# A change to a kernel

A Trainium2 kernel in raw Bass. Each change is traced through the code before it is run; then its result is given, and at the end why.

## The inputs

From the reference program:

~~~python
D_MODEL = 1024
BATCH = 1
SEQ = 256
DEPTH = 2
N_MEM = 256
HEAD_DIM = 64
MIX_WIDTH = D_MODEL
MEM_HEADS = 4
MEM_WIDTH = MEM_HEADS * HEAD_DIM
MAIN_WIDTH = MIX_WIDTH - MEM_WIDTH
SB_HEADS = MAIN_WIDTH // HEAD_DIM
CONV_WIDTH = 3
D_FF = -(-8 * D_MODEL // (3 * 256)) * 256
N_A_LAYERS = DEPTH // 2
N_B_LAYERS = DEPTH - N_A_LAYERS
BLOCK_Q = 128
EPS = 1e-6
DEPTH_2 = 1
GRID_W = 64
CTX_LEN = 256
N_MOD = 6
SGU_WIDTH = 1024
SGU_CHUNK = 128
SGU_GROUPS = 8
SGU_GROUP_DIM = SGU_WIDTH // SGU_GROUPS
GLA_HEADS = 4
GLA_KEY_DIM = D_MODEL // 2
GLA_VAL_DIM = D_MODEL
GLA_HEAD_K = GLA_KEY_DIM // GLA_HEADS
GLA_HEAD_V = GLA_VAL_DIM // GLA_HEADS
GLA_RANK = 16
GLA_GATE_NORMALIZER = 16.0
GLA_CHUNK = 64
D_FF_2 = 2816
CONV_K = 3
IN_SPLITS = (SGU_WIDTH, SGU_WIDTH, GLA_KEY_DIM, GLA_VAL_DIM, D_MODEL, D_MODEL, GLA_KEY_DIM, GLA_VAL_DIM, 2 * GLA_RANK)
D_IN = sum(IN_SPLITS)
OFF_KVG = sum(IN_SPLITS[:6])
_drawn_inputs = setup_inputs
def setup_inputs(seed=0):
    out = dict(first_inputs(seed))
    for name, value in second_inputs(seed + 1).items():
        if name != "x":
            out[name + "_2"] = value
    return out
def setup_inputs(seed=0):
    import zlib
    import numpy as np
    out = dict(_drawn_inputs(seed))
    spreads = {}
    factors = {'kv_norm': 17.176,
     'ffn_norm': 3.302,
     'mem_norm': 8.0,
     'final_norm': 2.761,
     'ctx_2': 3.027,
     'c_ctx_2': 4.365,
     'b_ada_2': 5.273,
     'sgu_ln_g_2': 26.73,
     'sgu_ln_b_2': 200.0,
     'sgu_b_2': 13.506,
     'gla_w2_2': 3.039,
     'gla_b2_2': 8.0,
     'gla_norm_g_2': 15.176,
     'ffn_conv_b_2': 64.0,
     'norm2_g_2': 5.302}
    for name, (base, spread) in spreads.items():
        noise = np.random.default_rng([zlib.crc32(name.encode()), seed]).standard_normal(out[name].shape)
        drawn = base * np.exp(spread * noise) if base else spread * noise
        out[name] = __import__('jax').numpy.asarray(drawn.astype(out[name].dtype))
    for name, factor in factors.items():
        out[name] = (out[name] * factor).astype(out[name].dtype)
    return out
~~~

## The kernel

This version passes the check below. Parts that the changes do not touch are left out, as marked.

~~~python
from contextlib import ExitStack
from itertools import chain
import numpy as np
import concourse.bass as bass
from concourse import mybir
P = 128
D = 1024
KC = D // P
T = 256
TT = T // P
FF = 2816
FC = FF // P
HD = 64
# ... lines 14 to 17 left out
NMOD = 48
GH = 4
GCH = 64
# ... lines 21 to 26 stand in the diff
F32 = mybir.dt.float32
F32R = mybir.dt.float32r
U32 = mybir.dt.uint32
# ... lines 30 to 39 left out
AT, N_SLOTS = {}, 0
for _name, _n in STAGES:
    AT[_name] = N_SLOTS
# ... lines 43 to 61 left out
def bank_of(n):
    first, cycle = max((AT[stage], cycle) for stage, cycle in BANK_CYCLES.items() if AT[stage] <= n)
    return cycle[(n - first) % len(cycle)]
# ... lines 65 to 75 left out
VEC_AT, VEC_N = {}, 0
# ... lines 77 to 99 left out
        self.nc, self.ctx, self.table = nc, ctx, table
# ... lines 101 to 106 left out
    def mark(self, name, *index, by=1):
        sem = SEMAPHORE.get(name, name)
        self.count[sem] = self.count.get(sem, 0) + by
        assert (name, *index) not in self.value, (name, index)
        self.value[(name, *index)] = self.count[sem]
        return self.sem(name), by
    def past(self, name, *index):
        return self.sem(name), self.table[(name, *index)] if self.table else 1
class Pace:
    def __init__(self):
        self.at = 1
# ... lines 118 to 127 left out
class Side:
    def __init__(self, *tasks):
        self.tasks = list(tasks)
    def step(self, times=1):
        for _ in range(times):
            while self.tasks:
                if next(self.tasks[0], "end") != "end":
                    break
                self.tasks.pop(0)
    def finish(self):
        while self.tasks:
            self.step()
def lo_by(n):
    return "lo_pool" if n % 2 and n >= AT["ffn2"] + RING else "lo_dve"
def norm_low(tag, k):
    return ("norm_lo_dve", tag, k)
# ... lines 144 to 146 left out
def build(nc, table, stream, vec, xT, memT, ctxT, c_rows, sq_consts, masks, scan_mask, sgu_bc, sgu_wT, gla_w2, out):
    pe, act, dve, pool, sp = nc.tensor, nc.scalar, nc.vector, nc.gpsimd, nc.sync
    with ExitStack() as ctx:
        def sb(name, shape, dt=F32):
            return ctx.enter_context(nc.sbuf_tensor(name, shape, dt))
        signals = Signals(nc, ctx, table)
        mark, past = signals.mark, signals.past
# ... lines 154 to 160 left out
        RS = sb("RS", [P, 2, T])
        G = [(sb(f"G_hi{i}", [P, T], F32R), sb(f"G_lo{i}", [P, T], F32R)) for i in range(2)]
        GF = sb("GF", [P, T])
        consts = sb("consts", [P, 3 * P])
        mask_sb = sb("mask_sb", [P, 3, P], U32)
        scan_m = sb("scan_m", [P, T])
        V = sb("V", [P, VEC_N])
        MOD = sb("MOD", [P, NMOD, 2])
        GS = sb("GS", [P, 3, KC])
        CROW = sb("CROW", [P, D])
# ... lines 171 to 180 stand in the diff
        def area(at, *shape):
            n = int(np.prod(shape))
            assert at + n <= 24832
            v = ARENA[:, at:at + n]
# ... lines 185 to 189 left out
        PS = ctx.enter_context(nc.psum_tensor("PS", [P, 8, 512], F32))
# ... lines 191 to 214 left out
        VB = [area(12288, TT, D), area(2048, TT, D)]
        QB, QD = area(1024, GH, T), area(14336, 2, GH, T)
# ... lines 217 to 223 stand in the diff
        KDT = SQ[:].rearrange("p c (a t) -> p (c a) t", a=2)
        RS4 = QD[:, 0]
        DEC = small[:, 32:64].rearrange("p (d h n) -> p d h n", d=2, h=GH)
        IMGS = area(0, 2, ROWS + 2, COLS + 2)
# ... lines 228 to 234 stand in the diff
        SH1, SC1, G1, SH2, SC2, G2 = (lambda c, b=0, k=k: MOD[:, 8 * k + c, b:b + 1] for k in range(6))
        def state(m, i):
            return ST[m][:, i] if m < GN - 1 else ST_LAST[i]
# ... lines 238 to 254 left out
        def sync_program():
# ... lines 256 to 258 left out
            for i, (kind, n) in enumerate(LOADS):
# ... lines 260 to 266 left out
                if (kind, n) == ("slot", AT["a_c"]):
                    sp.dma_start(CROW[:], c_rows[:, 0]).then_inc(*mark("c_in", 0, by=16))
# ... lines 269 to 274 left out
            for half in range(2):
                cs = slice(4 * half, 4 * half + 4)
                sp.wait_ge(*past("final", 4 * half + 3))
                sp.dma_start(out[:, cs], OUT[:, cs]).then_inc(*mark("stored", half, by=16))
            sp.wait_ge(*past("stored", 1))
        def pe_program():
# ... lines 281 to 321 left out
            def project(stage, count, h, release, side=None, ready=None, steps=1, order=range(KC)):
                assert n == AT[stage], (stage, n)
                for i in range(count):
                    b = bank_of(n)
                    claim(b)
                    tall(PS[:, b, 0:T], h, ready if i == 0 else None, order=order)
                    emptied[b] = [release(i)]
                    if side:
                        side.step(steps)
# ... lines 331 to 430 left out
            def ffn(l, tail=None):
                gate_up(l, 0, [("h_lo", l, k) for k in range(KC)], within=lambda: residual_sum(l))
                gate_up(l, 1)
                for j in range(2, FC):
                    beside = tail if j >= FC - 6 else None
                    gate_up(l, j, side=beside)
                    down(l, j - 2)
                    if beside:
                        beside.step()
                down(l, FC - 2)
                down(l, FC - 1)
# ... lines 442 to 486 left out
            def block1_end():
# ... lines 488 to 491 left out
                for k in range(KC):
                    if k % 2 == 0:
                        pe.wait_ge(*past("sq", "final", k // 2))
                    row = 32 * (k % 4)
                    last = mm(PS[row:row + 32, 4, 0:T], PAIR[:, k], SQ[:, k], k < 4, k >= 4)
                last.then_inc(*mark("quarters", "final"))
                yield from pace.to(6)
                pe.wait_ge(*past("quartered", "final"))
                for i in range(2):
                    last = mm(PS[:, 4 + i, 0:T], HALVES[:, i], RS[:, 0])
                last.then_inc(*mark("sum", "final"))
                emptied[4] = [("rs_ln", "final")]
                emptied[5] = [("norm_square",)]
            def log_decays(s, pace):
# ... lines 506 to 516 stand in the diff
            def transpose_kd(s, kd, pace, steps):
                for d in range(2):
                    yield from pace.to(steps[d])
# ... lines 520 to 631 left out
            def launch_norms():
# ... lines 633 to 639 left out
                pe.wait_ge(*past("rs", "mem0"))
# ... lines 641 to 670 left out
            side = Side(memory_attention(1), both(stick_schedule(stick_group, lambda: kept), stick_outputs()))
            project("b_q", MC, H, lambda i: ("q", i), side, None, 2)
            kv_ready = [norm_low("kv", k) for k in range(KC)]
            for i in range(MC):
                b = bank_of(n)
                claim(b)
                tall(PS[:, b, 0:T], Y, kv_ready if i == 0 else None)
                emptied[b] = [("k", i)]
                kept += 1
# ... lines 680 to 686 stand in the diff
            project("w_o1", KC, H, lambda i: ("added", 1, i), None, y_ready, order=(0, 1, 2, 3, 6, 7, 4, 5))
            ffn(1)
            side = Side(block1_end())
            side.step()
            project_tokens("ctx_v0", 512, CX, (0, 1), ("vb", 0, 0), side, 2)
# ... lines 692 to 698 stand in the diff
            project_tokens("v1", 512, H2, (2, 3), ("vb", 1, 1), side)
            side.finish()
            side = Side(linear_attention())
            project("u", KC, H2, lambda i: ("u", i), side)
            project_tokens("vs0", 512, H2, (0, 1), ("vsb", 0), side)
            project_tokens("vs1", 512, H2, (2, 3), ("vsb", 1), side)
            project("r", KC, H2, lambda i: ("r", i), side)
            project("ga", KC, H2, lambda i: ("ga", i), side)
# ... lines 707 to 730 left out
        def act_program():
# ... lines 732 to 734 left out
            def fill():
                nonlocal n
                if n >= N_SLOTS:
                    return
                at = raw_of("slot", n)
                act.wait_ge(*past(f"loaded{at}", "slot", n))
                if n >= RING:
                    act.wait_ge(*past("used", n - RING))
                act.activation(w_hi[n % RING][:], raw[at][:], ACT.Copy).then_inc(*mark("hi", n))
                n += 1
            def squares(tag, src, ready, at=SQ):
                for c in range(0, KC, 2):
                    if ready:
                        act.wait_ge(*past(*ready[c // 2]))
                    act.activation(at[:, c:c + 2], src[:, c:c + 2], ACT.Square).then_inc(*mark("sq", tag, c // 2))
            def power(tag, dst, src, scale, ready):
                act.wait_ge(*past(*ready))
                act.activation(dst, src, ACT.Ln, bias=EPS_COL, scale=scale).then_inc(*mark("rs_ln", tag))
                act.wait_ge(*past("rs_ln", tag))
                act.activation(dst, dst, ACT.Exp, scale=-0.5).then_inc(*mark("rs", tag))
            def copy_quarters(tag, b=4):
                act.wait_ge(*past("quarters", tag))
                act.activation(RS_OF[tag], PS[:, b, 0:T], ACT.Copy).then_inc(*mark("quartered", tag))
# ... lines 758 to 762 left out
            def norm_his(tag, dst, shift=None, via=SQ):
                for c in range(KC + 1):
                    if c:
                        k = c - 1
                        act.wait_ge(*past("norm", tag, k))
                        if shift is None:
                            act.activation(dst[0][:, k], via[:, k], ACT.Copy).then_inc(*mark("norm_hi", tag, k))
                        else:
                            act.activation(dst[0][:, k], via[:, k], ACT.Identity,
                                           bias=shift(k)).then_inc(*mark("norm_hi", tag, k))
# ... lines 773 to 784 left out
            def project(stage, count, evac, side=None, steps=1, then=None):
                for i in range(count):
                    evac(i, AT[stage] + i)
                    if then and i == count - 1:
                        then(i)
                    fill()
                    if then and i != count - 1:
                        then(i)
                    if side:
                        side.step(steps)
            def copied(dst, name, *index):
                def evac(i, s):
                    act.wait_ge(*past("used", s))
                    act.activation(dst[:, i], PS[:, bank_of(s), 0:T], ACT.Copy).then_inc(*mark(name, *index, i))
                return evac
# ... lines 800 to 806 stand in the diff
            def project_tokens(stage, width, dst, banks, name, index, side, steps=1):
                parts = KC * width // D
                for part in range(parts):
                    if part == parts - 1:
                        act.wait_ge(*past("used", AT[stage] + part))
                        act.activation(dst, PS[:, banks[0]:banks[1] + 1, 0:width],
                                       ACT.Copy).then_inc(*mark(name, *index))
                    fill()
                    side.step(steps)
            def memory_attention(l):
# ... lines 817 to 819 left out
                for h in range(MEMH):
# ... lines 821 to 824 left out
                    for t in range(TT):
                        i = 2 * h + t
                        act.activation(EX[:, i], PS[:, bs[h], t * T:(t + 1) * T], ACT.Exp, bias=nmx[:, i:i + 1],
                                       scale=HD ** -0.5, accum_out=sm[:, i:i + 1]).then_inc(*mark("ma_exp", l, i))
                for h in range(MEMH):
# ... lines 830 to 832 left out
                    act.activation(PT[:, h], PS[:, bs[h]], ACT.Copy).then_inc(*mark("ma_pt", l, h))
                for c in range(2):
                    yield from pace.to(10 + l + c)
                    act.wait_ge(*past("ma_out", l, c))
                    act.activation(Y_MEM[l][0][:, MC + c], PS[:, 4 + c, 0:T],
                                   ACT.Copy).then_inc(*mark("ma_hi", l, c))
                yield from pace.to(12 + l)
            def residual_square(l, into=None, g=None):
                def then(i):
                    act.wait_ge(*past("added", l, i))
                    act.activation(SQ[:, i], X[:, i], ACT.Square).then_inc(*mark("res_sq", l, i))
                    if into is not None:
                        act.activation(into[0][:, i], X[:, i], ACT.Copy, scale=g(i)).then_inc(*mark("h_hi", l, i))
                return then
            def hidden(l, j):
# ... lines 848 to 850 left out
                act.activation(G[j % 2][0][:], up_product(j), ACT.Copy).then_inc(*mark("g_hi", l, j))
            def context_silu():
                act.wait_ge(*past("c_in", 1))
                act.activation(CROW[:], CROW[:], ACT.Silu).then_inc(*mark("c_silu", 0))
                act.activation(CTX_ROW, CTX_ROW, ACT.Silu).then_inc(*mark("c_silu", 1))
            def ffn(l, tail=None):
                for j in range(FC):
                    beside = tail if j >= FC - 6 else None
                    act.wait_ge(*past("gate", l, j))
                    act.activation(GF[:], GF[:], ACT.Silu).then_inc(*mark("silu", l, j))
                    if j == 0:
                        hidden(l, j)
                    fill()
                    if beside:
                        beside.step()
                    fill()
                    if j == 0 and l == 0:
                        context_silu()
                    if beside:
                        beside.step()
                    if j:
                        hidden(l, j)
                    if j > 1:
                        fill()
                    if beside:
                        beside.step()
                fill()
            def stick_group(g):
# ... lines 879 to 883 left out
                act.activation(LN[:, hs], PS[:, 4:6, 0:NB], ACT.Abs, scale=HD ** -0.5).then_inc(*mark("z_abs", g))
                act.wait_ge(*past("z_abs", g))
                act.activation(LN[:, hs], LN[:, hs], ACT.Exp, scale=-1.0).then_inc(*mark("z_exp", g))
                act.wait_ge(*past("z_exp", g))
                act.activation(LN[:, hs], LN[:, hs], ACT.Ln, bias=1.0).then_inc(*mark("softplus", g))
                yield from nothing(3)
                act.wait_ge(*past("log_a", g))
                act.activation(ZS[:, hs], ZS[:, hs], ACT.Exp).then_inc(*mark("a", g))
                yield
            def stick_outputs():
                pace = Pace()
                for c in range(1, MC, 2):
                    yield from pace.to(14 + c)
                    act.wait_ge(*past("so", c))
                    act.activation(H[0][:, c - 1:c + 1], PS[:, 2 + c // 2].rearrange("p (c t) -> p c t", c=2),
                                   ACT.Copy).then_inc(*mark("so_hi", c // 2))
            def context_rms():
# ... lines 901 to 907 left out
                inverse_rms("ctx", b=5)
            def block1_end():
                pace = Pace()
                squares("final", X, [("x_add", 1, c) for c in range(KC // 2)])
                yield from pace.to(4)
                act.wait_ge(*past("quarters", "final"))
# ... lines 914 to 924 stand in the diff
                act.wait_ge(*past("rs_ln", "norm1"))
# ... lines 926 to 931 stand in the diff
                    act.wait_ge(*past("decay_z", s, d))
                    for hh in range(GH):
                        act.activation(tmp[:, d, hh], PS[:, 4 + 2 * d + hh // 2, (hh % 2) * T:(hh % 2 + 1) * T],
                                       ACT.Abs, bias=gain("gla_b2", d * GH + hh)).then_inc(*mark("decay_abs", s, d, hh))
                    act.wait_ge(*past("decay_abs", s, d, GH - 1))
                    act.activation(tmp[:, d], tmp[:, d], ACT.Exp, scale=-1.0).then_inc(*mark("decay_exp", s, d))
                    act.wait_ge(*past("decay_exp", s, d))
                    act.activation(tmp[:, d], tmp[:, d], ACT.Ln, bias=1.0).then_inc(*mark("decay_ln", s, d))
            def kept_decay(s, d, kd):
                act.wait_ge(*past("decay_left", s, d))
                act.activation(kd[:, d], kd[:, d], ACT.Exp, scale=1.0 / 16).then_inc(*mark("kd_exp", s, d))
            def transposed_kd(s, pace, steps):
                for d in range(2):
                    yield from pace.to(steps[d])
                    act.wait_ge(*past("kd_turned", s, d))
                    act.activation(KDT[:, 8 * d:8 * d + 8],
                                   PS[:, 4 + 2 * d:6 + 2 * d].rearrange("p b (i t) -> p (b i) t", i=4),
                                   ACT.Copy).then_inc(*mark("kdt", s, d))
            def context_states():
# ... lines 951 to 956 left out
                for i in range(2):
                    yield from pace.to(16 + i)
                    act.wait_ge(*past("ctx_state", i))
                    act.activation(ST[0][:, 4 * i:4 * i + 4],
                                   PS[:, 4 + 2 * i:6 + 2 * i].rearrange("p b (i v) -> p (b i) v", i=2),
                                   ACT.Copy).then_inc(*mark("st0", i))
# ... lines 963 to 974 left out
            def spatial_high(c):
                act.wait_ge(*past("sg_gated", c // 2))
                act.activation(Y2[0][:, c - 1:c + 1], UB[:, c - 1:c + 1], ACT.Copy).then_inc(*mark("sg_hi", c // 2))
            def linear_attention():
                pace = Pace()
                yield from log_decays(1, KI, pace)
                for d in range(2):
                    yield from pace.to(5 + 3 * d)
                    act.wait_ge(*past("scan", 1, d, GH - 1))
                    act.activation(QD[:, d], LA[:, d], ACT.Exp, scale=1.0 / 16).then_inc(*mark("q_exp", d))
                    act.activation(KI[:, d], LA[:, d], ACT.Exp, scale=-1.0 / 16).then_inc(*mark("k_exp", d))
# ... lines 986 to 988 left out
                    act.activation(DEC[:, d].rearrange("p h n -> p (h n)"), b4[:, :, e], ACT.Exp,
                                   scale=1.0 / 16).then_inc(*mark("dec", d))
# ... lines 991 to 1028 left out
            for half in range(2):
                act.wait_ge(*past(f"mem_half{half}"))
                for k in range(4 * half, 4 * half + 4):
                    act.activation(Y[0][:, k], MEM[:, k], ACT.Copy,
                                   scale=gain("mem_norm", k)).then_inc(*mark("norm_hi", "mem0", k))
# ... lines 1034 to 1049 left out
            act.wait_ge(*past("used", AT["mem_v0"] + 1))
            act.wait_ge(*past("rs_cols"))
            for t in range(TT):
                act.activation(VM[0][:, t], PS[:, 6 + t, 0:256], ACT.Copy,
                               scale=RS_COLS[:, t:t + 1]).then_inc(*mark("vm0", t))
            fill()
            def conv_first(i):
                act.wait_ge(*past("cu", i))
                act.activation(CV[:, i], CU[:, i, 0:T], ACT.Copy,
                               scale=gain("conv", i)).then_inc(*mark("conv0", i))
            def gated_hi(i):
                act.wait_ge(*past("gated", i))
                act.activation(Y[0][:, i], CV[:, i], ACT.Copy).then_inc(*mark("gated_hi", i))
# ... lines 1063 to 1098 left out
            project("ctx_lr", 1, keep_lr(0), side)
            project("ctx_k", GH, copied(KB[0], "kb", 0), side)
            side.finish()
            act.wait_ge(*past("so", MC - 1))
            act.dma_start(SB, sgu_bc).then_inc(*mark("late_in", 0, by=16))
            act.dma_start(WS, sgu_wT).then_inc(*mark("late_in", 1, by=16))
# ... lines 1105 to 1111 stand in the diff
            fill()
            project_tokens("ctx_v0", 512, VB[0][:, :, 0:512], (0, 1), "vb", (0, 0), side, 2)
            project_tokens("ctx_v1", 512, VB[0][:, :, 512:1024], (2, 3), "vb", (0, 1), side, 2)
            side.finish()
            side = Side(context_states())
            project("lr", 1, keep_lr(1), side)
# ... lines 1118 to 1131 left out
            def merged_hi(i):
                act.wait_ge(*past("merged", i))
                act.activation(Y2[0][:, i], GB[:, i], ACT.Copy).then_inc(*mark("merged_hi", i))
# ... lines 1135 to 1139 left out
            def conv_gate(j):
# ... lines 1141 to 1144 left out
                act.activation(IMGS[:, j % 2, 1:ROWS + 1, 1:COLS + 1], img, ACT.Copy).then_inc(*mark("img", j))
                act.activation(conv_sum(j), img, ACT.Identity, bias=gain("fconv_b", j),
                               scale=gain("fconv", j + 4 * FC)).then_inc(*mark("conv_mid", j))
# ... lines 1148 to 1170 left out
        def dve_program():
            n = 0
            def fill():
                nonlocal n
                if n < N_SLOTS and lo_by(n) == "lo_dve":
                    dve.wait_ge(*past("hi", n))
                    dve.tensor_tensor(w_lo[n % RING][:], raw[raw_of("slot", n)][:], w_hi[n % RING][:],
                                      ALU.subtract).then_inc(*mark("lo_dve", n))
                for a in MODS_AFTER.get(n, ()):
                    modulation(a)
                n += 1
            def modulation(a):
                at = raw_of("mod", a)
# ... lines 1184 to 1196 left out
                if a % KC == KC - 1:
                    k, both = a // KC, 2 if a < CTX_MODS else 1
                    group, at = slice(KC * k, KC * k + KC), VEC_AT["b_ada"] + KC * k
# ... lines 1200 to 1236 left out
            def ahead(count, side, steps=1):
                for _ in range(count):
                    side.step(steps)
                    fill()
            def project(stage, count, evac, side=None, then=None):
                for i in range(count):
                    evac(i, AT[stage] + i)
                    if then and i == count - 1:
                        then(i)
                    fill()
                    if then and i != count - 1:
                        then(i)
                    if side:
                        side.step()
# ... lines 1251 to 1298 left out
            def ffn(l, tail=None):
                dve.wait_ge(*past("rs", f"res{l}"))
                for j in range(FC):
                    side = tail if j >= FC - 6 else None
                    p = j % 2
                    dve.wait_ge(*past("used", gate_slot(l, j)))
                    if j:
                        dve.wait_ge(*past("hidden", l, j - 1))
                    dve.tensor_tensor(GF[:], PS[:, 2 * p, 0:T], RS[:, 0], ALU.mult).then_inc(*mark("gate", l, j))
                    if j:
                        fill()
                    if side:
                        side.step()
                    dve.wait_ge(*past("used", up_slot(l, j)))
                    dve.wait_ge(*past("silu_rs", l, j))
                    dve.tensor_tensor(up_product(j), PS[:, 2 * p + 1, 0:T], GF[:],
                                      ALU.mult).then_inc(*mark("hidden", l, j))
                    if j:
                        fill()
                    if side:
                        side.step()
                    hidden_low(l, j)
                    if j == 0:
                        fill()
                        fill()
                    if j > 1:
                        fill()
                    if side:
                        side.step()
                fill()
            def add_down(l, scale=None):
                for b in range(KC // 2):
# ... lines 1331 to 1334 left out
                    two = slice(2 * b, 2 * b + 2)
# ... lines 1336 to 1374 left out
            def stick_outputs():
                pace = Pace()
                for c in range(1, MC, 2):
                    yield from pace.to(14 + c)
                    dve.wait_ge(*past("so_hi", c // 2))
                    dve.tensor_tensor(H[1][:, c - 1:c + 1], PS[:, 2 + c // 2].rearrange("p (c t) -> p c t", c=2),
                                      H[0][:, c - 1:c + 1], ALU.subtract).then_inc(*mark("so_lo", c // 2))
            def scaled_gain(i, k, b, name):
# ... lines 1383 to 1388 stand in the diff
                yield from norms("kv", X, lambda c: gain("kv", c), ("mix1", RS[:, 0]), Y)
            def memory_norm():
                dve.wait_ge(*past("mem_in"))
                yield from norms("mem1", MEM, lambda c: gain("mem_norm", c), ("mem0", RS[:, 1]), Y,
                                 via=MEM)
            def context_norm():
                dve.wait_ge(*past("mod", 1))
                scaled_gain(0, 1, 1, "norm1")
                scaled_gain(1, 1, 0, "norm1")
                dve.wait_ge(*past("gs", 1))
                f = VEC_AT["final"]
                dve.tensor_tensor(GS[:, 1], GS[:, 1], V[:, f:f + KC], ALU.mult).then_inc(*mark("gs_final"))
                yield from norms("ctx", CTX, lambda c: GS[:, 0, c:c + 1], ("ctx", RS_OF["ctx"]), CX,
                                 lambda c: SH1(c, 1), CTX)
            def pair_weights():
                f = VEC_AT["final"]
# ... lines 1405 to 1410 stand in the diff
            def block1_end():
                pace = Pace()
                add_down(1)
                yield from pace.to(6)
                dve.wait_ge(*past("sum", "final"))
                dve.wait_ge(*past("rs_square", "final"))
                dve.tensor_tensor(RS[:, 1], PS[:, 5, 0:T], RS[:, 1], ALU.mult).then_inc(*mark("norm_square"))
                dve.wait_ge(*past("rs", "norm1"))
                dve.tensor_tensor(RS[:, 1], RS[:, 0], RS[:, 1], ALU.mult).then_inc(*mark("rs_both"))
# ... lines 1420 to 1424 left out
            def block1_output():
                dve.wait_ge(*past("norm_lo_dve", "norm1", KC - 1))
                for c in range(KC):
                    dve.scalar_tensor_tensor(X[:, c], X[:, c], gain("final", c), RS[:, 0], ALU.mult,
                                             ALU.mult).then_inc(*mark("x_final", c))
                    if c % 2:
                        yield
            def log_decays(s, tmp, pace, steps):
# ... lines 1433 to 1440 left out
                for d in range(2):
# ... lines 1442 to 1444 left out
                    dve.tensor_tensor(tmp[:, d], LA[:, d], tmp[:, d], ALU.subtract).then_inc(*mark("decay", s, d))
                    yield from pace.to(steps[d] + 1)
                    dve.wait_ge(*past("decay", s, d))
                    for hh in range(GH):
                        first = scan_m[:] if s else ONES[:, 0:1].to_broadcast([P, T])
                        src, dst = tmp[:, d, hh], LA[:, d, hh]
                        if d:
                            src, dst = src[:, ::-1], dst[:, ::-1]
# ... lines 1453 to 1461 left out
            def context_states():
                pace = Pace()
                dve.wait_ge(*past("norm_hi", "norm1", KC - 1))
# ... lines 1465 to 1490 left out
            def vs_units():
                mv = small[:, 24:28].rearrange("p (t a) -> p t a", t=2)
                dve.wait_ge(*past("rs", "sgu"))
# ... lines 1494 to 1496 left out
            def spatial_gated(c):
                two = slice(c - 1, c + 1)
# ... lines 1499 to 1508 left out
            def spatial_low(c):
                two = slice(c - 1, c + 1)
                dve.wait_ge(*past("sg_hi", c // 2))
                dve.tensor_tensor(Y2[1][:, two], UB[:, two], Y2[0][:, two],
                                  ALU.subtract).then_inc(*mark("sg_lo", c // 2))
# ... lines 1514 to 1524 left out
            def kept_decay(d):
# ... lines 1526 to 1529 left out
                dve.tensor_tensor(k4, b4[:, :, e:e + 1].to_broadcast([P, GH * GN, GCH]), b4,
                                  ALU.subtract).then_inc(*mark("decay_left", 1, d))
# ... lines 1532 to 1539 left out
            def kept_scores(d):
                dve.wait_ge(*past("sc_zero"))
                dve.wait_ge(*past("scores", d))
                dve.copy_predicated(SCF[:, d], mask_sb[:, 1 + d].unsqueeze(1).to_broadcast([P, 8, P]),
                                    PS[:, 4 + 2 * d:6 + 2 * d].rearrange("p b (i c) -> p (b i) c",
                                                                         i=4)).then_inc(*mark("sc", d))
            def silu_r(c):
                dve.wait_ge(*past("sig_r"))
                dve.scalar_tensor_tensor(RB[:, c], RB[:, c], gain("gla_g", c), GB[:, c], ALU.mult,
# ... lines 1549 to 1555 stand in the diff
                decayed_keys(1, 0, KD)
                yield from pace.to(9)
                decayed_queries(0)
# ... lines 1559 to 1598 left out
                for hh in range(GH):
                    yield from pace.to(37 + hh + hh // 2)
                    two = slice(2 * hh, 2 * hh + 2)
# ... lines 1602 to 1607 left out
            def ob_low(hh):
                two = slice(2 * hh, 2 * hh + 2)
                dve.wait_ge(*past("ob_hi", hh))
                dve.tensor_tensor(H2[1][:, two], SQ[:, two], H2[0][:, two],
                                  ALU.subtract).then_inc(*mark("ob_lo", hh))
            dve.memset(EPS_COL, EPS).then_inc(*mark("init", 0))
# ... lines 1614 to 1621 left out
            for c in range(0, KC, 2):
                dve.tensor_tensor(SQ[:, c:c + 2], MEM[:, c:c + 2], MEM[:, c:c + 2],
                                  ALU.mult).then_inc(*mark("sq_dve", "mem0", c // 2))
# ... lines 1625 to 1632 left out
            dve.wait_ge(*past("rs", "mem0"))
            for i in range(2):
                dve.wait_ge(*past("used", AT["mem_k0"] + i))
# ... lines 1636 to 1653 left out
            def gate_b(i, s):
                dve.wait_ge(*past("used", s))
                dve.wait_ge(*past("conv2", i))
                dve.tensor_tensor(CV[:, i], PS[:, bank_of(s), 0:T], CV[:, i], ALU.mult).then_inc(*mark("gated", i))
            def gated_low(i):
                dve.wait_ge(*past("gated_hi", i))
                dve.tensor_tensor(Y[1][:, i], CV[:, i], Y[0][:, i], ALU.subtract).then_inc(*mark("gated_lo", i))
# ... lines 1661 to 1674 left out
            side = Side(kv_norm())
            ahead(2, side, 2)
# ... lines 1677 to 1679 left out
            ahead(MC, side, 2)
            dve.wait_ge(*past("mask_kept", 1))
            for i in range(MC):
# ... lines 1683 to 1689 stand in the diff
            side = Side(block1_end())
            side.step()
            fill()
# ... lines 1693 to 1699 stand in the diff
            def branch_a(i, s):
                dve.wait_ge(*past("used", s))
                dve.wait_ge(*past("sig_a"))
                dve.tensor_tensor(GA[:, i], PS[:, bank_of(s), 0:T], GA[:, i], ALU.mult).then_inc(*mark("br_a", i))
# ... lines 1704 to 1707 left out
            def branch_b(i, s):
                dve.wait_ge(*past("used", s))
                dve.wait_ge(*past("sig_b"))
                dve.tensor_tensor(GB[:, i], PS[:, bank_of(s), 0:T], GB[:, i], ALU.mult).then_inc(*mark("br_b", i))
                dve.wait_ge(*past("br_b", i))
                dve.tensor_tensor(GB[:, i], GA[:, i], GB[:, i], ALU.add).then_inc(*mark("merged", i))
            def merged_low(i):
                dve.wait_ge(*past("merged_hi", i))
                dve.tensor_tensor(Y2[1][:, i], GB[:, i], Y2[0][:, i], ALU.subtract).then_inc(*mark("merged_lo", i))
# ... lines 1717 to 1751 left out
            dve.wait_ge(*past("rs", "out"))
            for c in range(KC):
                dve.scalar_tensor_tensor(OUT[:, c], X[:, c], gain("final2", c), RS[:, 0], ALU.mult,
                                         ALU.mult).then_inc(*mark("final", c))
        def pool_program():
            n = 0
            def fill():
                nonlocal n
                if n < N_SLOTS and lo_by(n) == "lo_pool":
                    pool.wait_ge(*past("hi", n))
                    pool.tensor_tensor(w_lo[n % RING][:], raw[raw_of("slot", n)][:], w_hi[n % RING][:],
                                       ALU.subtract).then_inc(*mark("lo_pool", n))
                n += 1
# ... lines 1765 to 1787 left out
            def ffn(l):
                for j in range(FC):
                    pool.wait_ge(*past("silu", l, j))
                    pool.tensor_tensor(GF[:], GF[:], RS[:, 0], ALU.mult).then_inc(*mark("silu_rs", l, j))
                    fills(2)
                    if j > 1:
# ... lines 1794 to 1807 stand in the diff
            output_projection(1)
            ffn(1)
            fills(8)
            fills(17)
            def linear_attention():
# ... lines 1813 to 1816 left out
                for half in range(2):
                    yield from pace.to(36 + 2 * half)
                    pool.wait_ge(*past("rs", f"head{half}"))
                    pool.wait_ge(*past("silu_r", KC - 1))
                    for hh in (2 * half, 2 * half + 1):
                        two = slice(2 * hh, 2 * hh + 2)
# ... lines 1823 to 1854 left out
def _fm(a):
    return np.ascontiguousarray(a.T.reshape(-1, P, a.shape[0]).transpose(1, 0, 2))
def _cols(v):
    v = v.reshape(-1, v.shape[-1])
    return v.reshape(v.shape[0], -1, P).transpose(2, 0, 1).reshape(P, -1)
def layout(i):
    w_ada = i["w_ada_2"][0]
    mods = w_ada.T.reshape(NMOD, P, D)
    a_in, w_in, kv, b_in = i["a_in"][0], i["w_in_2"][0], i["w_kv_shared"], i["b_in"][0]
# ... lines 1864 to 1871 stand in the diff
    up = i["ffn_w_up_2"][0]
    parts = [_tall(mkv[0], 0, 2), _wide(mkv[0], 256, 256)]
    parts += [_tall(a_in, 18, 2), _tall(a_in, 6, 12), _tall(a_in, 0, 6), _tall(i["w_o"][0], 0, KC)]
    parts += _ffn(i["w_gate"][0], i["w_up"][0], i["w_down"][0])
    parts += [_tall(mkv[1], 0, 2), _wide(mkv[1], 256, 256), _tall(b_in, MC, 2), _tall(b_in, 0, MC), _tall(kv, 0, MC), _wide(kv, MAIN, 512),
              _wide(kv, MAIN + 512, 256), lr, _tall(w_in, k, 4), _tall(i["w_o"][1], 0, KC)]
# ... lines 1878 to 1898 left out
    a, b = np.arange(P)[:, None], np.arange(P)[None, :]
    consts = np.concatenate([a == b, a + b >= 0, a >= b], axis=1).astype(np.float32)
    same = a // GCH == b // GCH
    masks = np.stack([a < b, same & (a <= b), same & (a >= b)], axis=1).astype(np.uint32)
    scan = np.broadcast_to((np.arange(T) % GCH != 0).astype(np.float32), (P, T)).copy()
    w2 = i["gla_w2_2"][0]
    return {
        "stream": stream, "vec": vec, "xT": _fm(i["x"][0]), "memT": _fm(i["mem"][0]), "ctxT": _fm(i["ctx_2"][0]),
# ... lines 1907 to 1913 stand in the diff
    from concourse.bass_utils import run_bass_kernel_spmd
    arrays = layout({k: np.asarray(v) for k, v in inputs.items()})
# ... lines 1916 to 1925 left out
~~~

## The check

Each version is built for the chip and then run in the instruction-level simulator with its race detector on. The run must end, and the outputs must be finite and agree with the reference within bounds. A version can fail by a data race, a semaphore race, a deadlock, NaN or inf, wrong values, a read of memory that it has not written, or a refusal by the build. The simulator fills memory that was never written with NaN and refuses most reads of bytes that still belong to an earlier tile.

## Change 1, to the kernel above

~~~diff
--- before.py
+++ after.py
@@ -21,6 +21,7 @@
 GN = T // GCH
 ROWS, COLS = 4, 64
 RANK = 16
+STACK = 96
 EPS = 1e-6
 RING = 4
 RAW = 6
@@ -171,10 +172,14 @@
         EPS_COL = sb("EPS_COL", [P, 1])[:]
         small = sb("small", [P, 64])
         W2 = sb("W2", [P, 512])
-        LR = sb("LR", [P, 2, T])
+        LR = sb("LR", [P, T])
+        CTX_LR = sb("CTX_LR", [P, T], F32R)
         with ExitStack() as shared:
             ARENA = shared.enter_context(nc.sbuf_tensor("ARENA", [P, 24832], F32))
-        sb("below", [P, 15488])
+        sb("below", [P, 8192])
+        W2S, X_LR = sb("W2S", [P, 2, 512], F32R), sb("X_LR", [P, T], F32R)
+        LRS = [CTX_LR[0:STACK], X_LR[0:STACK]]
+        sb("between", [P, 15488 - 8192 - 1024 - T])
         CX_lo, CX_hi = sb("CX_lo", [P, KC, T], F32R), sb("CX_hi", [P, KC, T], F32R)
         CX = (CX_hi, CX_lo)
         sb("above", [P, 24832 - 19584])
@@ -217,7 +222,8 @@
         KI, KD = area(4096, 2, GH, T), area(6144, 2, GH, T)
         CKI, CKD = KI, KD
         ST = [area(at, 2 * GH, 256) for at in (16384, 18432, 12288)]
-        ST_LAST = [CROW[:, k * 256:(k + 1) * 256] for k in range(GH)] + [two[:, k] for two in (LR, RS) for k in range(2)]
+        ST_LAST = [CROW[:, k * 256:(k + 1) * 256] for k in range(GH)] + [W2[:, 0:256], W2[:, 256:512],
+                                                                        RS[:, 0], RS[:, 1]]
         SC = KD
         SCF = SC.rearrange("p d h (t c) -> p d (h t) c", t=TT)
         LA = SQ[:].rearrange("p (d h) t -> p d h t", d=2)
@@ -228,7 +234,7 @@
         OUT = area(0, KC, T)
         H2, Y2 = Y, H
         RS_COLS = small[:, 32:34]
-        RS_OF = {"mem0": RS[:, 1], "mix0": RS[:, 0], "mix1": RS[:, 0], "ctx": LR[:, 1], "out": RS[:, 0]}
+        RS_OF = {"mem0": RS[:, 1], "mix0": RS[:, 0], "mix1": RS[:, 0], "ctx": LR[:], "out": RS[:, 0]}
         def gain(name, c):
             at = VEC_AT[name] + c
             return V[:, at:at + 1]
@@ -506,11 +512,11 @@
                 for d in range(2):
                     yield from pace.to(1 + d)
                     claim(4 + 2 * d, 5 + 2 * d)
-                    pe.wait_ge(*past("lr", s))
+                    pe.wait_ge(*past("w2_lo", d))
+                    pe.wait_ge(*past("lr_lo", s))
                     for hh in range(GH):
                         last = mm(PS[:, 4 + 2 * d + hh // 2, (hh % 2) * T:(hh % 2 + 1) * T],
-                                  W2[32 * d:32 * d + RANK, hh * P:(hh + 1) * P],
-                                  LR[32 * d:32 * d + RANK, s], hh % 2 == 0, True)
+                                  W2S[0:STACK, d, hh * P:(hh + 1) * P], LRS[s], hh % 2 == 0, True)
                     last.then_inc(*mark("decay_z", s, d))
                     emptied[4 + 2 * d] = emptied[5 + 2 * d] = [("decay_abs", s, d, GH - 1),
                                                                ("decay_min", s, d, GH - 1)]
@@ -680,7 +686,7 @@
                 side.step()
             project_tokens("kv_v0", 512, Y, (0, 1), ("vs", 0), side)
             project_tokens("kv_v1", 256, Y, (2, 3), ("vs", 1), side)
-            project("ctx_lr", 1, CX, lambda i: ("lr", 0), side, [norm_low("ctx", k) for k in range(KC)])
+            project("ctx_lr", 1, CX, lambda i: ("lr_lo", 0), side, [norm_low("ctx", k) for k in range(KC)])
             project("ctx_k", GH, CX, lambda i: ("kb", 0, i), side)
             side.finish()
             y_ready = [("so_lo", c // 2) for c in range(MC)] + [("ma_lo", 1, c) for c in range(2)]
@@ -692,7 +698,7 @@
             project_tokens("ctx_v1", 512, CX, (2, 3), ("vb", 0, 1), side, 2)
             side.finish()
             side = Side(context_states())
-            project("lr", 1, H2, lambda i: ("lr", 1), side, [norm_low("norm1", k) for k in range(KC)])
+            project("lr", 1, H2, lambda i: ("lr_lo", 1), side, [norm_low("norm1", k) for k in range(KC)])
             project("k", GH, H2, lambda i: ("kb", 1, i), side)
             project("q", GH, H2, lambda i: ("qb", i), side)
             project_tokens("v0", 512, H2, (0, 1), ("vb", 1, 0), side)
@@ -800,7 +806,7 @@
             def keep_lr(s):
                 def evac(i, at):
                     act.wait_ge(*past("used", at))
-                    act.activation(LR[:, s], PS[:, bank_of(at), 0:T], ACT.Copy).then_inc(*mark("lr", s))
+                    act.activation(LRS[s], PS[0:STACK, bank_of(at), 0:T], ACT.Copy).then_inc(*mark("lr_hi", s))
                 return evac
             def left(i, s):
                 pass
@@ -914,11 +920,11 @@
                 act.activation(RS[:, 0], PS[:, 4, 0:T], ACT.Copy).then_inc(*mark("quartered", "final"))
                 yield from pace.to(6)
                 act.wait_ge(*past("sum", "final"))
-                act.activation(LR[:, 1], PS[:, 4, 0:T], ACT.Ln, bias=EPS_COL,
+                act.activation(LR[:], PS[:, 4, 0:T], ACT.Ln, bias=EPS_COL,
                                scale=1.0 / (16 * D)).then_inc(*mark("rs_ln", "final"))
                 act.wait_ge(*past("rs_ln", "final"))
-                act.activation(RS[:, 1], LR[:, 1], ACT.Exp, scale=-1.0).then_inc(*mark("rs_square", "final"))
-                act.activation(RS[:, 0], LR[:, 1], ACT.Exp, scale=-0.5).then_inc(*mark("rs", "final"))
+                act.activation(RS[:, 1], LR[:], ACT.Exp, scale=-1.0).then_inc(*mark("rs_square", "final"))
+                act.activation(RS[:, 0], LR[:], ACT.Exp, scale=-0.5).then_inc(*mark("rs", "final"))
                 act.wait_ge(*past("norm_square"))
                 act.activation(RS[:, 1], RS[:, 1], ACT.Ln, bias=EPS_COL,
                                scale=1.0 / (16 * D)).then_inc(*mark("rs_ln", "norm1"))
@@ -926,6 +932,12 @@
                 act.activation(RS[:, 1], RS[:, 1], ACT.Exp, scale=-0.5).then_inc(*mark("rs", "norm1"))
                 yield from pace.to(8)
                 yield from norm_his("norm1", H2, lambda c: SH1(c))
+            def rank_weights():
+                act.wait_ge(*past("second_in", 2))
+                for d in range(2):
+                    act.activation(W2S[0:STACK, d], W2[0:STACK], ACT.Copy,
+                                   scale=gain("halves", d)[0:STACK]).then_inc(*mark("w2_hi", d))
+                yield
             def log_decays(s, tmp, pace):
                 for d in range(2):
                     yield from pace.to(2 + d)
@@ -1105,7 +1117,7 @@
             project("w_o1", KC, left, then=residual_square(1, H2, lambda c: gain("ffn1", c)))
             inverse_rms("res1")
             act.preload_act_table(ACT.Silu)
-            ffn(1)
+            ffn(1, Side(rank_weights()))
             exp_set()
             side = Side(block1_end())
             side.step()
@@ -1383,6 +1395,10 @@
                 at = VEC_AT[name]
                 dve.scalar_tensor_tensor(GS[:, i], MOD[:, 8 * k:8 * k + 8, b], 1.0, V[:, at:at + 8], ALU.add,
                                          ALU.mult).then_inc(*mark("gs", i))
+            def rank_low(s, at):
+                dve.wait_ge(*past("lr_hi", s))
+                dve.tensor_tensor(LRS[s][32:64], PS[32:64, bank_of(at), 0:T], LRS[s][32:64],
+                                  ALU.subtract).then_inc(*mark("lr_lo", s))
             def kv_norm():
                 dve.wait_ge(*past("norm_hi", "mix1", KC - 1))
                 dve.wait_ge(*past("norm_lo_dve", "mix1", KC - 1))
@@ -1405,6 +1421,10 @@
                 squared = V[:, f:f + KC].rearrange("p (c a) -> p c a", a=1).to_broadcast([P, KC, 16])
                 for i in range(2):
                     dve.tensor_scalar(HALVES[:, i], ONES, gain("halves", i), None, ALU.mult)
+                for d in range(2):
+                    dve.wait_ge(*past("w2_hi", d))
+                    dve.scalar_tensor_tensor(W2S[64:STACK, d], W2[64:STACK], gain("halves", d)[64:STACK],
+                                             W2S[64:STACK, d], ALU.mult, ALU.subtract).then_inc(*mark("w2_lo", d))
                 dve.memset(PAIR[:, :, 0:16], 1.0)
                 dve.tensor_tensor(PAIR[:, :, 16:32], squared, squared, ALU.mult).then_inc(*mark("pair"))
                 yield
@@ -1549,7 +1569,7 @@
                                          ALU.mult).then_inc(*mark("silu_r", c))
             def linear_attention():
                 pace = Pace()
-                dve.wait_ge(*past("second_in", 3))
+                dve.wait_ge(*past("second_in", 2))
                 yield from log_decays(1, KI, pace, (3, 6))
                 yield from pace.to(8)
                 kept_decay(1)
@@ -1683,7 +1703,9 @@
                 kept += 1
                 side.step()
                 fill()
-            ahead(11, side)
+            ahead(6, side)
+            rank_low(0, AT["ctx_lr"])
+            ahead(5, side)
             side.finish()
             project("w_o1", KC, residual(1), then=residual_low(1, H2, lambda c: gain("ffn1", c)))
             ffn(1, Side(pair_weights()))
@@ -1693,7 +1715,10 @@
             ahead(8, side, 2)
             side.finish()
             side = Side(both(context_states(), block1_output()))
-            ahead(17, side)
+            side.step()
+            rank_low(1, AT["lr"])
+            fill()
+            ahead(16, side)
             side.finish()
             side = Side(linear_attention())
             ahead(5 * KC, side)
@@ -1794,14 +1819,13 @@
                         fill()
                 fills(2)
             pool.wait_ge(*past("x_in"))
-            for i, (dst, src) in enumerate(((mask_sb[:], masks), (scan_m[:], scan_mask), (W2[0:RANK, :], gla_w2[0]),
-                                            (W2[32:32 + RANK, :], gla_w2[1]))):
+            for i, (dst, src) in enumerate(((mask_sb[:], masks), (scan_m[:], scan_mask), (W2[0:STACK], gla_w2))):
                 pool.dma_start(dst, src).then_inc(*mark("second_in", i, by=16))
             fills(8)
             fills(2 + 3 * MC)
             output_projection(0)
             ffn(0)
-            pool.wait_ge(*past("second_in", 3))
+            pool.wait_ge(*past("second_in", 2))
             pool.memset(AM.bitcast(U32), 0).then_inc(*mark("mask_kept", 0))
             pool.tensor_copy(FMASK, causal).then_inc(*mark("mask_kept", 1))
             fills(2 + 2 + 2 + MC + MC + 6 + 5)
@@ -1864,8 +1888,8 @@
     at = np.cumsum([0, 8, 8, 4, 8, 8, 8, 4, 8])
     u, vs, q, r, ga, gb, k, v, lr_at = (int(a) for a in at)
     wlr = np.zeros((D, P), np.float32)
-    wlr[:, 0:RANK] = w_in[:, lr_at * P:lr_at * P + RANK]
-    wlr[:, 32:32 + RANK] = w_in[:, lr_at * P + RANK:lr_at * P + 2 * RANK]
+    for at in range(0, STACK, 2 * RANK):
+        wlr[:, at:at + 2 * RANK] = w_in[:, lr_at * P:lr_at * P + 2 * RANK]
     lr = _tall(wlr, 0, 1)
     mkv = i["w_mem_kv"]
     values = [_wide(w_in, v * P, 512), _wide(w_in, v * P + 512, 512)]
@@ -1907,7 +1931,7 @@
         "c_rows": np.ascontiguousarray(np.broadcast_to(c2, (P, 2, D))), "sq_consts": consts, "masks": masks, "scan_mask": scan,
         "sgu_bc": np.ascontiguousarray(np.broadcast_to(i["sgu_b_2"][0], (P, KC, P))),
         "sgu_wT": np.ascontiguousarray(i["sgu_w_2"][0].transpose(2, 0, 1)),
-        "gla_w2": np.ascontiguousarray(w2),
+        "gla_w2": np.tile(w2.reshape(2 * RANK, 512), (STACK // (2 * RANK), 1)),
     }
 def kernel(**inputs):
     import concourse.bacc as bacc
~~~

### Trace

1. The diff, hunk by hunk.
- `STACK = 96` is new.
- `LR` shrinks to `[P, T]`; `CTX_LR` is a new F32R `[P, T]`. `W2S` `[P, 2, 512]` and `X_LR` `[P, T]` overlay ARENA, and filler `between` is added.
- `ST_LAST` entries 4 and 5 move from LR to the halves of W2. `RS_OF["ctx"]` becomes `LR[:]`.
- `log_decays` on PE waits `w2_lo`, `lr_lo` and contracts over 96 rows.
- The `ctx_lr` and `lr` bank releases become `("lr_lo", s)`.
- `keep_lr` writes `LRS[s]` and marks `lr_hi`. ACT `block1_end` uses `LR[:]`.
- ACT gains `rank_weights`, run as the tail of `ffn(1)`.
- DVE gains `rank_low`, and `pair_weights` gains `w2_lo` work. `ahead(11)` is split 6/5 and `ahead(17)` becomes step, `rank_low`, fill, 16.
- Pool issues three `second_in` DMAs; waits use index 2.
- Host: `wlr` and `gla_w2` are replicated three times.

2. Space. The overlay was 15488 words before CX. Now 8192 + 1024 + 256 + (15488 − 8192 − 1024 − 256 = 6016) = 15488. CX keeps its address. Outside the overlay, LR loses 256 words and CTX_LR adds 256, so the total is unchanged. W2S covers ARENA words 8192 to 9215 and X_LR 9216 to 9471.

3. Do printed areas overlap those words? QB is 1024 to 2047, VB[1] 2048 to 4095, KI 4096 to 6143, KD 6144 to 8191, VB[0] from 12288, QD from 14336, and the ST areas start at 12288, 16384 and 18432. None touches 8192 to 9471. The areas in lines 191 to 214 are left out, so UB, RB, GA and GB cannot be placed. This stays open, without evidence of a clash.

4. Arithmetic of the stacked product. `w2.reshape(2 * RANK, 512)` gives 32 rows, d=0 in 0..15 and d=1 in 16..31; the tile makes 96. `wlr` columns 0..31, 32..63 and 64..95 each hold the 32 low-rank columns, so PS rows match. The loop reuses the name `at`, but `u, vs, ..., lr_at` were unpacked into integers before it.
Does `halves` select the right rows? PAIR puts ones in columns 0..15 and squares in 16..31 of each 32-row strip, and HALVES separates these two sums. With scale `1.0 / (16 * D)` and 16 equal rows per strip, `halves` must be 1 where p % 32 < 16 for 0, and the other half for 1. That is exactly the d mask needed. Its definition is not printed, but its existing use fixes it.

5. High and low parts. ACT writes W2S rows 0..95 as rounded weights; DVE changes rows 64..95 to weight minus rounded. ACT writes LRS rows 0..95 as rounded activations; DVE changes rows 32..63 to PSUM minus rounded. The row groups give hi·hi, hi·lo and lo·hi. Only lo·lo is missing, which is small. Rows of the other direction multiply a zero weight. The value is right.

6. Operand legality. `W2[64:STACK]`, the gain slice and `W2S[64:STACK, d]` all start at partition 64, one quadrant. `rank_low` has one PSUM input and one SBUF input, both starting at 32, which respects the one-PSUM-input rule on the Trainium skill's PSUM page. The matmul has both SBUF operands at partition 0 with 96 rows and 256 output columns within a bank. Both in-place DVE operations read and write the same element positions.

7. First reads. Pool writes `W2[0:STACK]` in DMA index 2, value 48. ACT waits `second_in` 2, so all three DMAs have landed before rows 0..95 are read. A wait for 48 of a total of 48 cannot be met by partial increments. LRS rows 0..95 are all written before PE reads: PE waits `lr_lo`, and DVE waits `lr_hi` before marking it. W2S is likewise ordered through `w2_hi` and `w2_lo`. Rows 96..127 of W2, never loaded, are read by nobody until the state writes.

8. PSUM bank of ctx_lr. ACT reads after `used`, DVE reads after `lr_hi`, and PE reuses the bank after `lr_lo`. No two engines meet there. The same chain holds for s=1.

9. Deadlock in the tail of `ffn(1)`? FC=22, so the tail starts at j=16. DVE does gate 16, fill, then the step waiting `w2_hi`. ACT waits gate 16 (already issued), does silu, one fill, then `beside.step()`, which issues both `w2_hi`. That ACT fill is the one the DVE fill just waited for. The ACT step waits only on an old DMA. No cycle.

10. `rank_low(1)`: does its wait add a cycle? ACT evacuates `lr` before its fill of slot lr+4, if the lead is RING=4. DVE's following `fill()` needs that `hi`, so it already implied the evacuation. The preceding `side.step()` stays in front, as in the old `ahead`. Nothing is added, and norm1 lows were issued before, since `block1_end` is finished.

11. `rank_low(0)`. MC=6; kv_v0 takes 4 slots, kv_v1 takes 2, ctx_lr 1, ctx_k 4, total 11. After `ahead(6)` the place is exactly ctx_lr. Here `rank_low` precedes the seventh side step, where formerly that step came before the fill. PE needs `norm_low("ctx", k)` for all k before ctx_lr. If the last such low sat in DVE's seventh step, DVE would wait on itself. The side composition is in lines 1677 to 1679, left out. ACT must issue its last ctx `norm_hi` before its own ctx_lr evacuation, so within the six preceding steps at the latest, and DVE's earlier `ahead` calls step twice per slot. That makes an earlier finish likely but does not prove it.

12. Reuse of LR and W2. LR holds the ctx inverse rms, read by `context_norm`, then is rewritten in `block1_end` after a whole ffn. W2's last readers are `rank_weights` and `pair_weights`; the final states come in linear attention, after PE waited `w2_lo` and the decays passed. The `ST_LAST` count is still 4+2+2=8. Former LR state storage no longer meets the low-rank activations, which moved away.

13. CTX_LR has its own storage and only `rank_low(0)` and the s=0 product read it. X_LR is written after `norm1`, when the older attention data is past. `DVE linear_attention` waits `second_in` 2, covering the scan mask at index 1. No printed reader of index 3 or of the old `lr` mark remains.

14. Weighing. The riskiest new access is the DVE update of `LRS[s][32:64]` between the ACT write and the PE read; `pe.wait_ge(*past("lr_lo", s))` together with `dve.wait_ge(*past("lr_hi", s))` closes it. Open risks are a deadlock at `rank_low(0)` and an unseen ARENA overlap. Neither follows from printed lines, so the forecast is that the version passes.

Verdict before the run: it passes the check (chance of passing: 75 in 100).

### Result

The version passed the check. It also gave the right result on a Trainium2 chip.

## Why change 1 passed

A near version failed with a semaphore race:

~~~text
SemaphoreRace: Pool (I-15335) waits for semaphore $211 second_in >= 16, which can be met by Pool (I-15266) (incremented it to 16) and also by Pool (I-15268) (incremented it to 48): on hardware the wait may pass after either.
~~~

From that version to this one:

~~~diff
--- before.py
+++ after.py
@@ -1570,5 +1570,5 @@
             def linear_attention():
                 pace = Pace()
-                dve.wait_ge(*past("second_in", 1))
+                dve.wait_ge(*past("second_in", 2))
                 yield from log_decays(1, KI, pace, (3, 6))
                 yield from pace.to(8)
@@ -1826,5 +1826,5 @@
             output_projection(0)
             ffn(0)
-            pool.wait_ge(*past("second_in", 0))
+            pool.wait_ge(*past("second_in", 2))
             pool.memset(AM.bitcast(U32), 0).then_inc(*mark("mask_kept", 0))
             pool.tensor_copy(FMASK, causal).then_inc(*mark("mask_kept", 1))
~~~

The change cuts the `second_in` DMAs from four to three, so their marks become 16, 32 and 48. All three are issued back to back on Pool, with no wait between them. The wait before `pool.memset(AM.bitcast(U32), 0)` and the wait in DVE's `linear_attention` both use `past("second_in", 2)`. That is 48, the whole total, and only the full sum of the three transfers can meet it.

The near version had Pool wait on index 0, which is 16. Its message says that I-15266 (16) and also I-15268 (48) can meet `second_in >= 16`. These are likely the mask load and the `W2[0:STACK]` load. The deciding rule comes from the message and from the Trainium skill's DMA page. A DMA's increment of 16 is up to sixteen separate completions, and DMAs in flight that share one semaphore can fill a lower count before the first has landed. A Pool wait of 16 could therefore pass with the masks incomplete before `pool.tensor_copy(FMASK, causal)`, if `causal` comes from them; its definition is not printed.

DVE's wait on index 1 (32 of 48) is also below the total, but it comes after DVE's waits for `w2_hi`, which ACT marks only behind its own wait for 48, so all three loads have landed by then. The message names only Pool's wait, and a version with DVE's alone was not run. Before the change both waits used index 3, 64 of 64, which was also the total.

The trace in hindsight. The forecast was right. Step 7 decided it with "A wait for 48 of a total of 48 cannot be met by partial increments", but it applied this to ACT's wait. Step 13 reached DVE's `second_in` 2 only as coverage of the scan mask. Pool's own wait, the one the near run reports, was never examined. Steps 3 and 11 rested on left-out lines and said so; step 4 inferred the `halves` values, and step 10 rested on an assumed lead of RING=4. The pass settles the doubts of steps 3 and 11 for this build: no overlap fault in ARENA and no deadlock at `rank_low(0)` appeared, and the chip's result was right too.

To carry over. When several DMAs in flight share one semaphore and their number changes, recompute every wait on it, on every engine, and check that each asks for the full total, unless the waiting engine already knows that the increments it counts have landed, or every increment it leaves out is ordered after the wait or after the increments it counts.
